# A change to a kernel

A Trainium2 kernel in raw Bass. Each change is traced through the code before it is run; then its result is given, and at the end why.

## The inputs

From the reference program:

~~~python
D_MODEL = 1024
BATCH = 1
SEQ = 256
DEPTH = 2
N_MIXERS = 2
N_RET_LAYERS = (DEPTH + 1) // 2
N_MLA_LAYERS = DEPTH // 2
DN_ALPHA = (2.0 * DEPTH) ** 0.25
DN_BETA = (8.0 * DEPTH) ** -0.25
LN_EPS = 1e-5
ROPE_BASE = 10000.0
RET_HEADS = 4
RET_DK = D_MODEL // RET_HEADS
RET_DV = 2 * RET_DK
RET_HK = RET_HEADS * RET_DK
RET_HV = RET_HEADS * RET_DV
RET_IN = 2 * RET_HK + 2 * RET_HV
RET_CHUNK = 128
MLA_HEADS = 8
MLA_NOPE = 128
MLA_ROPE = 64
MLA_VDIM = 128
MLA_Q_RANK = 384
MLA_KV_RANK = 256
MLA_IN = MLA_Q_RANK + MLA_KV_RANK + MLA_ROPE
MLA_QBLOCK = 128
PEER_HEADS = 8
PEER_NKEYS = 128
PEER_EXPERTS = PEER_NKEYS * PEER_NKEYS
PEER_DKEY = 256
PEER_HALF = PEER_DKEY // 2
PEER_TOPK = 16
PEER_TOKEN_BLOCK = 128
DEPTH_2 = 1
CHUNK = 64
QBLK = 128
MEM_LEN = 256
EPS = 1e-6
POOL_WIDTH = D_MODEL // 4
POOL_GROUPS = 4
POOL_GDIM = POOL_WIDTH // POOL_GROUPS
POOL_WINDOWS = (2, 4, 8, 16)
RWKV_WIDTH = D_MODEL // 4
RWKV_HEAD = 64
RWKV_HEADS = RWKV_WIDTH // RWKV_HEAD
def setup_inputs(seed=0):
    out = dict(first_inputs(seed))
    for name, value in second_inputs(seed + 1).items():
        if name != "x":
            out[name + "_2"] = value
    return out
def setup_inputs(seed=0):
    import zlib
    import numpy as np
    out = dict(_drawn_inputs(seed))
    spreads = {}
    factors = {'ret_gn_g': 8.0,
     'ret_gn_b': 7.889,
     'mla_q_norm': 8.0,
     'mla_kv_norm': 8.0,
     'mix_norm_g_2': 2.836,
     'pool_scale_2': 7.436,
     'rwkv_w2_2': 7.55,
     'rwkv_a0_2': 5.796,
     'rwkv_k_k_2': 6.921,
     'rwkv_k_a_2': 4.163,
     'rwkv_ln_w_2': 8.0,
     'rwkv_ln_b_2': 8.0,
     'diff_q_norm_2': 6.175,
     'diff_k_norm_2': 6.185,
     'diff_lk1_2': 4.37,
     'diff_lk2_2': 4.976,
     'diff_subln_2': 5.862,
     'xa_norm_g_2': 8.0,
     'mem_norm_g_2': 8.0,
     'xa_q_norm_2': 8.0,
     'xa_k_norm_2': 8.0,
     'ffn_norm_g_2': 12.47,
     'ffn_conv_b_2': 17.614}
    for name, (base, spread) in spreads.items():
        noise = np.random.default_rng([zlib.crc32(name.encode()), seed]).standard_normal(out[name].shape)
        drawn = base * np.exp(spread * noise) if base else spread * noise
        out[name] = __import__('jax').numpy.asarray(drawn.astype(out[name].dtype))
    for name, factor in factors.items():
        out[name] = (out[name] * factor).astype(out[name].dtype)
    return out
~~~

## The kernel

This version passes the check below. Parts that the changes do not touch are left out, as marked.

~~~python
from contextlib import ExitStack
import numpy as np
import concourse.bass as bass
from concourse import mybir
F32 = mybir.dt.float32
F32R = mybir.dt.float32r
I32 = mybir.dt.int32
U32 = mybir.dt.uint32
BF16 = mybir.dt.bfloat16
ALU = mybir.AluOpType
ACT = mybir.ActivationFunctionType
AX = mybir.AxisListType.X
P = 128
T = 256
TB = T // P
D = 1024
KD = D // P
BANK = 512
# ... lines 19 to 22 left out
ALPHA = 4.0 ** 0.25
# ... lines 24 to 30 left out
MLA_SCALE = float((NOPE + ROPE) ** -0.5)
PH, NK, TOPK = 8, 128, 16
# ... lines 33 to 62 left out
BY_ACT = ("ret_in0", "ret_in1", "ret_in2", "ret_in3", "ret_in4", "ret_in5", "ret_out",
# ... lines 64 to 66 left out
          "xa_wk_2", "xa_wq_2", "xa_wv_2", "xa_wo_2", "up0", "up1", "up2", "up3", "up4", "up5", "down")
# ... lines 68 to 78 left out
            "G1B", "U0", "ex3", "pT", "osq", "ort", "yrt", "mem0", "rT", "mem1"]
POOL_TOLD = ["pairs", "blank", "Qblank", "aoff1", "aoff2", "aoff3", "aoff4", "aoff5", "AB"]
NORMS = ("ln_mix_g", "ln_mix_b", "ln_ffn_g", "ln_ffn_b", "mix_norm_g_2", "xa_norm_g_2", "ffn_norm_g_2", "mem_norm_g_2")
# ... lines 82 to 87 stand in the diff
    return [(name, layer, k * P, P, ((c0, cols),)) for k in range(k_tiles)]
def weight_plan(phases):
    plan = []
    for phase in phases:
# ... lines 92 to 95 left out
        if phase.startswith("peer"):
# ... lines 97 to 99 left out
            plan.append((phase + "_u", [("u_turned", l, n, P, ((0, 1024),)) for n in range(NK)]))
            plan.append((phase + "_v", [("peer_v", l, n, P, ((0, 1024),)) for n in range(NK)]))
# ... lines 102 to 146 left out
    before = np.tile(np.concatenate([s < t, s <= t], 1).astype(np.float32), (2, 1))
# ... lines 148 to 153 left out
def columns(x):
    def cols(v, p):
# ... lines 156 to 182 left out
    def next(self):
        return self.mark(self.step)
    def mark(self, sem, by=1):
        n = self.counts.setdefault(id(sem), Count())
        self.last = (sem, n.up(by))
        return sem, by
# ... lines 189 to 193 left out
        self.served = served
# ... lines 195 to 213 left out
        self.base, self.at, self.end = base, start, start + size
# ... lines 215 to 226 left out
def build(nc, x, out, phases=PHASES):
    ctx = ExitStack()
    with ctx:
# ... lines 230 to 243 left out
        stats = lasting.take(4, 2, 6)
        mv = lasting.take(2, 2)
        var8 = lasting.take(8, 2)
        rstd = lasting.take(16)
# ... lines 248 to 284 left out
        def ps(b0, n, parts=P):
            return psum[0:parts, b0:b0 + n, :].rearrange("p a b -> p (a b)")
        ring_loaded = [sem(f"ring_loaded{n}") for n in range(RING)]
        chunks_done = sem("chunks_done")
        psum_for_vec, psum_for_act = sem("psum_for_vec"), sem("psum_for_act")
        vec_served, act_served = sem("vec_served"), sem("act_served")
        vec_for_act, act_for_vec = sem("vec_for_act"), sem("act_for_vec")
# ... lines 292 to 306 left out
        stored, out_ready = sem("stored"), sem("out_ready")
# ... lines 308 to 311 left out
        begin, end, n_chunks = {}, {}, 0
        for key, chunks in plan:
# ... lines 314 to 319 left out
        for key, chunks in plan:
# ... lines 321 to 337 left out
        def everywhere(ap, parts=P):
# ... lines 339 to 510 left out
        def _(sync):
# ... lines 512 to 518 left out
            def load(n, k, src):
                if n >= RING:
                    sync.wait_ge(*split_done(n - RING))
                cols = src.shape[-1] * (src.shape[1] if len(src.shape) == 3 else 1)
# ... lines 523 to 543 left out
            def mixer_params():
                sync.wait_ge(weights_ready, 2 * NK)
# ... lines 546 to 551 left out
            for key, chunks in plan:
                phase = key[:5]
                for i, (name, l, r0, k, runs) in enumerate(chunks):
                    if key.endswith("_v") and phase in experts_before:
                        if i < STORE_LAG:
                            keep_hidden(phase, NK - STORE_LAG + i)
                        fetch_hidden(phase, i)
                        src = x["peer_v"][l].rearrange("(i j) d -> i j d", j=NK)[i]
# ... lines 560 to 568 left out
                        sync.wait_ge(*pe_told.of("kT"))
                        sync.dma_start(A["mixers"]["mem"], x["mem_2"][0].rearrange("(b p) d -> p b d", p=P)).then_inc(mem_loaded, 16)
                    if key.endswith("_q1") and i == 3:
# ... lines 572 to 581 stand in the diff
            norms_at += len(norms.get(phase, []))
            loads[phase], norm_loads[phase] = 16 * at, 16 * norms_at
        @block.gpsimd
        def _(gp):
            own = Last(pool_step)
            def done():
                gp.wait_ge(*own.last)
            def pool_mixers(a):
# ... lines 590 to 593 left out
                gp.wait_ge(weights_ready, 2 * NK)
# ... lines 595 to 629 left out
            for phase in phases:
                if phase == "mla":
                    pool_mla(A[phase])
                if phase.startswith("peer"):
                    for n in range(begin[phase + "_u"], begin[phase + "_u"] + BY_POOL):
# ... lines 635 to 640 left out
        def _(pe):
            banks = Banks({"v": vec_served, "a": act_served})
            to_pe, act_to_pe = Count(), Count()
            def hold(bs):
                for who, served in banks.served.items():
                    owed = [banks.of[b][1] for b in bs if b in banks.of and banks.of[b][0] is served]
                    if owed:
                        pe.wait_ge(served, max(owed))
            def arrived(n):
                pe.wait_ge(*split_done(n))
            def parts(n):
                return ring_hi[:, n % SPLIT, :], ring_lo[:, n % SPLIT, :]
            def passes(o, a, b, first, last):
                for i, (p, q) in enumerate(((0, 0), (0, 1), (1, 0))):
                    mm = pe.matmul(o, a[p], b[q], start=(first and i == 0),
                                   stop=(last and i == 2), skip_group_check=True)
                return mm
# ... lines 658 to 670 stand in the diff
                        pe.wait_ge(vec_for_pe, to_pe.up())
                    if streamed and k % 2 == 0:
# ... lines 673 to 683 stand in the diff
                        for tb in range(TB):
                            for c in range(0, tiles, BANK):
                                todo.append((ps(b0 + 2 * tb + c // BANK, 1)[:, 0:min(BANK, tiles - c)],
                                             [v[:, tb * P:(tb + 1) * P] for v in act_],
                                             [v[:, c:min(c + BANK, tiles)] for v in w], True))
                    else:
                        for i in range(tiles):
                            todo.append((ps(b0 + i // 2, 1)[:, (i % 2) * T:(i % 2) * T + T],
                                         [v[:, i * P:(i + 1) * P] for v in w], act_, i % 2 == 0))
                    for i, (o, a, b, first) in enumerate(todo):
                        mm = passes(o, a, b, k == 0 and first, k == kk - 1)
# ... lines 695 to 702 stand in the diff
                for k in range(n_k):
                    for tb in range(TB):
                        mm = pe.transpose(ps(b0 + k // per, 1, k_rows)[:, (k % per) * T + tb * P:(k % per) * T + (tb + 1) * P],
                                          src(k, tb), ident)
                    if k == n_k // 2 - 1:
                        mm.then_inc(psum_for_vec, 1)
                mm.then_inc(psum_for_act if who == "va" else psum_for_vec, 1)
# ... lines 710 to 713 left out
            def stream_T(src, first=False, scaled=False, who="a"):
                hold(range(4))
                for tb in range(TB):
# ... lines 717 to 720 left out
                    for k in range(KD):
# ... lines 722 to 727 left out
                        if tb == TB - 1 and k % 2:
                            mm.then_inc(psum_for_act if who == "a" else psum_for_vec, 1)
# ... lines 730 to 735 left out
            def pe_retention(a):
# ... lines 737 to 756 left out
                mm.then_inc(psum_for_vec, 1)
                decayed = banks.lend(range(4, 8), "v")
                def heads(tb):
# ... lines 760 to 764 left out
                    mm.then_inc(psum_for_vec, 1)
# ... lines 766 to 791 left out
            def pe_peer(phase, a):
# ... lines 793 to 812 left out
                def hidden(i):
# ... lines 814 to 824 left out
                    mm.then_inc(chunks_done, 1)
                def turn_routes():
# ... lines 827 to 832 left out
                    mm.then_inc(psum_for_vec, 1)
# ... lines 834 to 847 left out
                for i in range(NK):
                    hidden(i)
                    if i == TURN_AFTER:
# ... lines 851 to 866 stand in the diff
                                           start=(i == 0 and w == 0), stop=(i == NK - 1 and w == 2), skip_group_check=True)
                    return mm
# ... lines 869 to 879 stand in the diff
            def pe_mla(a):
                hold(range(4, 8))
                panel("mla_in", hk, "tokens", 4, MLA_IN, streamed=True)
# ... lines 883 to 891 left out
                mm.then_inc(psum_for_vec, 1)
                pe.wait_ge(*banks.lend(range(3), "v"))
                toks = []
                for n in range(2):
                    b0 = 4 * (1 - n)
                    hold(range(b0, b0 + 3))
                    for k in range(3):
                        c = begin[f"mla_uq{n}"] + k
                        arrived(c)
                        w = [v[:, 0:768].rearrange("p (h e) -> p h e", h=4) for v in parts(c)]
# ... lines 902 to 909 left out
                        mm.then_inc(chunks_done, 1)
                    toks += [banks.lend([b0, b0 + 1], "a"), banks.lend([b0 + 2], "v")]
                for n in range(2):
                    b0 = 4 * (1 - n)
                    hold(range(b0, b0 + 4))
                    for k in range(2):
# ... lines 916 to 926 left out
                        mm.then_inc(chunks_done, 1)
# ... lines 928 to 938 left out
                for n in range(2):
                    hold(range(4 * n, 4 * n + 4))
                    for tb in range(TB):
# ... lines 942 to 948 left out
                        mm.then_inc(psum_for_vec, 1)
# ... lines 950 to 953 left out
                for n in range(2):
# ... lines 955 to 961 left out
                    mm.then_inc(psum_for_vec, 1)
# ... lines 963 to 1181 left out
            def pe_cross(a):
# ... lines 1183 to 1205 left out
                for tb in range(TB):
# ... lines 1207 to 1211 left out
                    mm.then_inc(psum_for_vec, 1)
# ... lines 1213 to 1220 left out
                mm.then_inc(psum_for_vec, 1)
# ... lines 1222 to 1269 left out
        def _(vec):
            own = Last(vec_step)
            psum_v, from_act = Count(), Count()
            def done():
                vec.wait_ge(*own.last)
# ... lines 1275 to 1281 left out
            def split_to(end_):
                while n_split.n < min(end_, n_chunks):
                    n = n_split.n
                    if n in pool_count:
                        n_split.up()
                        continue
                    k, wide = chunk_size[n]
                    if n in tile_count:
                        vec.wait_ge(tile_hi, tile_count[n])
                        lower(n % RING, n % SPLIT, split_count[n], k, wide)
                    else:
                        vec.wait_ge(ring_loaded[n % RING], 16 * (n // RING + 1))
                        if n >= SPLIT:
                            vec.wait_ge(chunks_done, n - SPLIT + 1)
                        round_to(ring_hi[0:k, n % SPLIT, 0:wide], ring[0:k, n % RING, 0:wide]).then_inc(chunk_hi, 1)
                        vec.wait_ge(chunk_hi, hi_count[n])
                        lower(n % RING, n % SPLIT, split_count[n], k, wide)
                    n_split.up()
            def more(k, key):
                split_to(min(n_split.n + k, end[key] + SPLIT))
            def panel_done(key):
                split_to(end[key] + SPLIT)
                vec.wait_ge(chunks_done, end[key])
            def moments(src, tb):
                for c in range(2):
                    vec.bn_stats(stats[:, 2 * tb + c, 0, :], src[:, tb, c * BANK:(c + 1) * BANK]).then_inc(*own.next())
                done()
                vec.bn_aggr(mv[:, tb, :], stats[:, 2 * tb:2 * tb + 2, 0, :]).then_inc(*own.next())
                done()
            def inverse_root(tb):
                r = rstd[:, tb:tb + 1]
# ... lines 1313 to 1315 left out
            def add_block(key, b0, tb, scale, mark):
                if tb == 0:
                    from_psum()
                else:
                    vec.wait_ge(chunks_done, end[key])
                if scale is None:
                    i = vec.tensor_tensor(h[:, tb, :], h[:, tb, :], ps(b0 + 2 * tb, 2), ALU.add)
# ... lines 1323 to 1338 stand in the diff
                inverse_root(1)
                yield 1
            def ln_stream(key, b0, phase, after):
                norm = A[phase]["norm"]
                for tb in ln_moments(key, b0):
                    vec.tensor_scalar(h[:, tb, :], h[:, tb, :], mv[:, tb, 0:1], rstd[:, tb:tb + 1],
                                      ALU.subtract, ALU.mult).then_inc(*own.mark(vec_for_pe))
                split_to(end[key] + 2)
                take_lows(FIRST_KEY[after])
                vec.wait_ge(norm_loaded, norm_loads[phase])
                for i, op in enumerate((ALU.mult, ALU.add)):
# ... lines 1350 to 1354 left out
            def ln_whole(key, b0, phase, after):
                norm = A[phase]["norm"]
                vec.memset(rstd[:, 15:16], RMS_EPS).then_inc(*own.next())
                vec.wait_ge(norm_loaded, norm_loads[phase])
                for tb in ln_moments(key, b0, between=lambda: turn_scale(0)):
                    vec.scalar_tensor_tensor(h[:, tb, :], h[:, tb, :], mv[:, tb, 0:1], norm[:, 0, :],
                                             ALU.subtract, ALU.mult).then_inc(*own.next())
                    done()
                    vec.scalar_tensor_tensor(h[:, tb, :], h[:, tb, :], rstd[:, tb:tb + 1], norm[:, 1, :],
                                             ALU.mult, ALU.add).then_inc(*own.mark(vec_for_act))
                    done()
                    if tb:
                        vec.tensor_copy(misc[:, 511:512], iota[:, 0:1]).then_inc(*own.mark(phase_done))
                        split_to(end[key] + 2)
                        turn_scale(1)
                take_lows(FIRST_KEY[after])
            def turn_scale(tb):
                r = rstd[:, 8 + tb:9 + tb]
                vec.wait_ge(act_for_vec, from_act.up())
                vec.reciprocal(r, r).then_inc(*own.next())
                done()
                vec.tensor_scalar(diag[:, tb, :], ident, r, None, ALU.mult).then_inc(*own.mark(vec_for_pe))
# ... lines 1377 to 1391 stand in the diff
                    vec.wait_ge(act_for_vec, from_act.up())
                    part = slice(2 * i, 2 * i + 2)
                    vec.tensor_tensor(hT[:, 1, part, :], turned_[:, part, :], hT[:, 0, part, :].bitcast(F32), ALU.subtract).then_inc(
# ... lines 1395 to 1397 left out
            def take_columns(ahead, g=None, b=None):
                for i in range(KD // 2):
                    from_psum()
                    for k in range(2 * i, 2 * i + 2):
                        src = ps(i, 1)[:, (k % 2) * T:(k % 2 + 1) * T]
                        if g is None:
                            op = vec.tensor_copy(full[:, k % 2, :], src)
                        elif b is None:
# ... lines 1406 to 1408 left out
                        op.then_inc(*(served() if k % 2 else own.next()))
# ... lines 1410 to 1417 left out
            def take_turned(dst, b0):
                vec.wait_ge(psum_for_vec, psum_v.up())
# ... lines 1420 to 1427 left out
            def feed(key, src, first=0):
                for k in range(first, end[key] - begin[key], 4):
                    if k >= KD:
                        split_to(begin[key] + k - 4 + SPLIT)
                        vec.wait_ge(chunks_done, begin[key] + k - 4)
# ... lines 1433 to 1438 left out
            def take_matrix(dst, b0=0):
                for i in range(2):
                    vec.wait_ge(psum_for_vec, psum_v.up())
                    take_split(dst[:, 0, 4 * i:4 * i + 4, :], dst[:, 1, 4 * i:4 * i + 4, :], b0 + 2 * i, 2)
            def reduced(dst, ang, turn, quarter):
                vec.tensor_scalar(turn, ang, 1.0 / (2 * np.pi), 0.25 if quarter else 0.0, ALU.mult, ALU.add).then_inc(*own.next())
# ... lines 1445 to 1458 left out
            def vec_retention(a, phase):
# ... lines 1460 to 1467 left out
                vec.tensor_copy(a["turn"], a["ang"]).then_inc(*own.mark(vec_for_act))
# ... lines 1469 to 1510 left out
                def normed(tb):
                    from_psum()
                    for hd in range(RET_HEADS):
                        vec.bn_stats(stats[:, hd, 0, :], ps(4 + hd, 1)).then_inc(*own.next())
                    done()
                    for hd in range(RET_HEADS):
                        vec.bn_aggr(var8[:, 4 * tb + hd, :], stats[:, hd, 0, :]).then_inc(*own.next())
                    done()
                    r = rstd[:, 4 * tb:4 * tb + 4]
                    vec.tensor_scalar(r, var8[:, 4 * tb:4 * tb + 4, 1], LN_EPS, None, ALU.add).then_inc(*own.mark(vec_for_act))
# ... lines 1521 to 1533 left out
                def gated(half, ahead):
                    cols = slice(1024 * half, 1024 * (half + 1))
                    vec.wait_ge(*silu_done[half])
                    for tb in range(TB):
                        y = a["y"][:, tb, cols]
                        vec.tensor_tensor(y, y, a["g"][:, tb, cols], ALU.mult).then_inc(*(own.mark(vec_for_pe) if tb else own.next()))
# ... lines 1540 to 1555 left out
                split_to(begin["ret_out"] + 6)
                turned(hT, 0)
                ln_stream("ret_out", 4, phase, "peer0")
            def rms_stream(src, dst, gain, loaded):
                for tb in range(TB):
                    for c in range(2):
                        vec.bn_stats(stats[:, 2 * tb + c, 0, :], src[:, tb, c * BANK:(c + 1) * BANK]).then_inc(*own.next())
                done()
                for tb in range(TB):
                    vec.bn_aggr(mv[:, tb, :], stats[:, 2 * tb:2 * tb + 2, 0, :]).then_inc(*own.next())
                done()
                r = rstd[:, 0:TB]
                vec.tensor_tensor(r, mv[:, :, 0], mv[:, :, 0], ALU.mult).then_inc(*own.next())
                done()
                vec.scalar_tensor_tensor(r, r, RMS_EPS, mv[:, :, 1], ALU.add, ALU.add).then_inc(*own.mark(vec_for_act))
# ... lines 1571 to 1575 left out
                done()
                for tb in range(TB):
                    vec.tensor_scalar(dst[:, tb, :], dst[:, tb, :], rstd[:, tb:tb + 1], None, ALU.mult).then_inc(
                        *(own.mark(vec_for_pe) if tb == TB - 1 else own.next()))
# ... lines 1580 to 1589 stand in the diff
                    vec.tensor_copy(misc[:, 511:512], iota[:, 0:1]).then_inc(*own.mark(phase_done))
                    done()
            def softmax(src, p, top, total, last):
# ... lines 1593 to 1595 left out
                vec.tensor_tensor(rows_, src, bcast(top, 2, T), ALU.subtract).then_inc(*own.mark(vec_for_act))
# ... lines 1597 to 1603 left out
            def served():
                return own.mark(vec_served)
            def from_psum():
                vec.wait_ge(psum_for_vec, psum_v.up())
            def rooted(v, scale, eps):
                vec.tensor_scalar(v, v, scale, eps, ALU.mult, ALU.add).then_inc(*own.mark(vec_for_act))
# ... lines 1610 to 1613 left out
            def vec_mla(a, phase):
                half = ROPE // 2
                split_to(end["mla_in"] + 2)
                vec.wait_ge(chunks_done, end["mla_in"])
# ... lines 1618 to 1620 left out
                vec.tensor_scalar(r[:, 2:4], r[:, 2:4], 1.0 / KV_RANK, LN_EPS, ALU.mult, ALU.add).then_inc(*own.mark(vec_for_act))
# ... lines 1622 to 1654 left out
                for i in range(2):
                    b0 = 4 * (1 - i)
                    panel_done(f"mla_ukv{i}")
                    vec.tensor_copy(a["v"][:, :, i * BANK:(i + 1) * BANK],
                                    ps(b0 + 2, 2).rearrange("p (b c) -> p b c", b=TB)).then_inc(*served())
                def tops(n, tb):
# ... lines 1661 to 1664 left out
                    vec.tensor_scalar(top, top, -MLA_SCALE, None, ALU.mult).then_inc(*own.mark(vec_for_act))
# ... lines 1666 to 1688 left out
            def vec_mixers(a):
                cols, zm, z = a["cols"], a["zm"], a["z"]
# ... lines 1691 to 1717 left out
                for hb in range(2):
                    vec.tensor_scalar(a["kk"][:, hb, :], k_[:, hb, :], cols[:, 2, hb:hb + 1], None, ALU.mult).then_inc(*own.next())
# ... lines 1720 to 1735 left out
                vec.tensor_tensor(a["kk"], a["kk"], a["kk2"], ALU.mult).then_inc(*own.next())
# ... lines 1737 to 1840 left out
                for b in range(1, LEVELS):
# ... lines 1842 to 1847 left out
                    for half, us in zip("AB", HALVES):
                        part = slice(us[0], us[-1] + 1)
# ... lines 1850 to 1931 left out
                def take_mem(half):
                    part = slice(4 * half, 4 * half + 4)
# ... lines 1934 to 1946 left out
            def vec_cross(a, phase):
# ... lines 1948 to 1964 left out
                vec.tensor_tensor(gain, gain, a["cols"][:, 1, :], ALU.mult).then_inc(*own.next())
# ... lines 1966 to 2012 left out
                for half in range(2):
                    part = slice(4 * half, 4 * half + 4)
# ... lines 2015 to 2063 left out
            def vec_peer(a, phase):
# ... lines 2065 to 2134 left out
                def take_routes():
                    rest = a["rest"]
                    vec.wait_ge(psum_for_vec, psum_v.up())
# ... lines 2138 to 2211 left out
        def _(act):
            own = Last(act_step)
            psum_a, from_vec = Count(), Count()
            def done():
                act.wait_ge(*own.last)
# ... lines 2217 to 2223 left out
            def hi_to(end_):
                while ahead.n < end_:
                    n = ahead.n
                    k, wide = chunk_size[n]
                    act.wait_ge(ring_loaded[n % RING], 16 * (n // RING + 1))
                    if n >= SPLIT:
                        act.wait_ge(chunks_done, n - SPLIT + 1)
                    act.activation(ring_hi[0:k, n % SPLIT, 0:wide], ring[0:k, n % RING, 0:wide], ACT.Copy).then_inc(tile_hi, 1)
                    ahead.up()
# ... lines 2233 to 2240 left out
            def root(v):
                act.wait_ge(vec_for_act, from_vec.up())
                act.activation(v, v, ACT.Sqrt).then_inc(*own.mark(act_for_vec))
            def mean_root(tb):
                act.wait_ge(vec_for_act, from_vec.up())
                r = rstd[:, 8 + tb:9 + tb]
                act.activation(A["mixers"]["zm"].rearrange("p a b -> p (a b)")[:, 0:D], h[:, tb, :], ACT.Square, accum_out=r).then_inc(*own.next())
                done()
                act.activation(r, r, ACT.Sqrt, scale=1.0 / D, bias=rstd[:, 15:16]).then_inc(*own.mark(act_for_vec))
            def columns_by_act(key, g, b=None):
                act.wait_ge(input_loaded, 32)
                for i in range(KD // 2):
                    act.wait_ge(psum_for_act, psum_a.up())
                    for k in range(2 * i, 2 * i + 2):
                        src = ps(i, 1)[:, (k % 2) * T:(k % 2 + 1) * T]
                        mark = own.mark(act_served) if k % 2 else own.next()
                        if b is None:
                            act.activation(turned_[:, k, :], src, ACT.Copy, scale=g[:, k:k + 1]).then_inc(*mark)
                        else:
                            act.activation(turned_[:, k, :], src, ACT.Identity, scale=g[:, k:k + 1], bias=b[:, k:k + 1]).then_inc(*mark)
                    done()
                    part = slice(2 * i, 2 * i + 2)
                    act.activation(hT[:, 0, part, :], turned_[:, part, :], ACT.Copy).then_inc(*own.mark(act_for_vec))
# ... lines 2264 to 2270 stand in the diff
                columns_by_act(after, g, b)
                hi_to(begin[after] + 8)
            def act_retention(a):
# ... lines 2274 to 2278 left out
                act.activation(lg, lg, ACT.Ln, scale=-1.0, bias=1.0).then_inc(*own.mark(act_for_vec))
                hi_to(SPLIT + 1)
                act.wait_ge(vec_for_act, from_vec.up())
# ... lines 2282 to 2284 left out
                act.wait_ge(vec_for_act, from_vec.up())
                dec = a["decay"].rearrange("p a b -> p (a b)")
                act.activation(dec, dec, ACT.Exp).then_inc(*own.mark(act_for_vec))
                for n, b0 in enumerate((4, 0, 0, 0)):
                    key = f"ret_in{n + 2}"
                    if n == 2:
                        hi_to(begin[key] + 6)
                        root(rstd[:, 0:4])
# ... lines 2293 to 2296 left out
                    act.wait_ge(chunks_done, end[key])
# ... lines 2298 to 2302 left out
            def in_place(v, func, **kw):
                act.wait_ge(vec_for_act, from_vec.up())
# ... lines 2305 to 2312 left out
            def act_mla(a):
                hi_to(end["mla_in"] + 2)
                act.wait_ge(chunks_done, end["mla_in"])
                for tb in range(TB):
                    for i, (c0, w) in enumerate(((0, Q_RANK), (Q_RANK, KV_RANK))):
                        act.activation(a["sq"][:, tb, c0:c0 + w], ps(4 + 2 * tb, 2)[:, c0:c0 + w], ACT.Square,
                                       accum_out=rstd[:, 2 * i + tb:2 * i + tb + 1]).then_inc(
                            *(own.mark(act_for_vec) if tb and i else own.next()))
                root(rstd[:, 0:4])
                for key, dst in (("mla_uq", "qnT"), ("mla_ukv", "knT")):
                    for n in range(2):
                        hi_to(end[f"{key}{n}"] + 2)
                        act.wait_ge(chunks_done, end[f"{key}{n}"])
# ... lines 2326 to 2330 left out
                for n in range(2):
                    for tb in range(TB):
                        act.wait_ge(vec_for_act, from_vec.up())
                        for i in range(4):
                            act.activation(a["p"][n][:, tb, i, :], ps(4 * n + 2 * tb + i // 2, 1)[:, (i % 2) * T:(i % 2 + 1) * T], ACT.Exp,
                                           scale=MLA_SCALE, bias=a["top"][:, n, tb, i:i + 1], accum_out=a["sum"][:, n, tb, i:i + 1]
# ... lines 2337 to 2340 left out
            def act_mixers(a):
# ... lines 2342 to 2358 left out
                def slots(n, b0, dst, name):
                    hi_to(end[f"slots{n}"] + 2)
                    act.wait_ge(chunks_done, end[f"slots{n}"])
# ... lines 2362 to 2373 left out
                for w, (dst, name) in enumerate((("sg", "lw"), ("a", "a"))):
                    for hb in range(2):
                        act.activation(a[dst][:, hb, :], ps(4 + w, 1)[:, hb * T:(hb + 1) * T], ACT.Sigmoid,
                                       bias=a["cols"][:, w, hb:hb + 1]).then_inc(*(tell(name) if hb else own.next()))
# ... lines 2378 to 2385 left out
                act.activation(flat(a["Pd"]), flat(a["L"]), ACT.Exp, scale=-DECAY).then_inc(*tell("Pd"))
                act.activation(flat(a["Pi"]), flat(a["L"]), ACT.Exp, scale=DECAY).then_inc(*tell("Pi"))
                from_vec_("Lp")
                act.activation(flat(a["Pp"]), flat(a["Pp"]), ACT.Exp, scale=-DECAY).then_inc(*tell("Pp"))
# ... lines 2390 to 2415 left out
                act.wait_ge(chunks_done, end["pool_in"])
                act.activation(a["pv"][:, :, 0:POOL_W], ps(1, 3).rearrange("p (b c) -> p b c", c=BANK)[:, 0::2, 0:POOL_W], ACT.Copy).then_inc(*tell("pl"))
# ... lines 2418 to 2469 left out
                def mem_half(half, b0):
                    from_pe(f"memT{half}")
                    gains_ = norm_col("mem_norm_g_2", 0)
                    for k in range(4 * half, 4 * half + 4):
                        act.activation(a["memT"][:, k, :], ps(b0 + k % 4 // 2, 1)[:, (k % 2) * T:(k % 2 + 1) * T], ACT.Copy,
                                       scale=gains_[:, k:k + 1]).then_inc(*own.next())
                    done()
                    part = slice(4 * half, 4 * half + 4)
                    act.activation(hTm[:, 0, part, :], a["memT"][:, part, :], ACT.Copy).then_inc(*tell(f"mem{half}"))
# ... lines 2479 to 2489 left out
            def act_cross(a):
# ... lines 2491 to 2498 left out
                act.wait_ge(chunks_done, end["xa_wk_2"])
# ... lines 2500 to 2507 left out
                for i in range(KD):
                    act.activation(a["kT"][:, i, :], ps(4 + i // 2, 1)[:, (i % 2) * T:(i % 2 + 1) * T], ACT.Copy,
                                   scale=a["cols"][:, 0, i % 2:i % 2 + 1]).then_inc(*(own.mark(act_served) if i == 7 else own.next()))
                hi_to(end["xa_wq_2"] + 2)
                act.wait_ge(chunks_done, end["xa_wq_2"])
# ... lines 2513 to 2521 left out
                act.wait_ge(vec_for_act, from_vec.up())
                qinv = a["qinv"].rearrange("p b h -> p (b h)")
                act.activation(qinv, qinv, ACT.Sqrt).then_inc(*own.mark(act_for_vec))
                act.wait_ge(vec_for_act, from_vec.up())
                for tb in range(TB):
                    for i in range(XH):
                        act.activation(a["p"][:, tb, i, :], ps(4 + 2 * tb + i // 2, 1)[:, (i % 2) * T:(i % 2 + 1) * T], ACT.Exp,
                                       scale=a["qinv"][:, tb, i:i + 1], bias=a["top"][:, tb, i:i + 1], accum_out=a["sum"][:, tb, i:i + 1]
# ... lines 2530 to 2534 left out
                act.wait_ge(chunks_done, end["xa_wv_2"])
                act.activation(a["v"][:, 0, :], ps(0, 2), ACT.Copy).then_inc(*own.mark(act_served))
                hi_to(end["xa_wv_2"] + 3)
                for half in range(2):
                    act.wait_ge(psum_for_act, psum_a.up())
# ... lines 2540 to 2547 stand in the diff
                    w = min(4, FF_TILES - 4 * n)
                    hi_to(end[f"up{n}"] + 4)
                    act.wait_ge(vec_for_act, from_vec.up())
                    v = a["conv"][:, n % 2, 0:w, :].rearrange("p a b -> p (a b)")
                    act.activation(v, v, ACT.Gelu).then_inc(*own.mark(act_for_vec))
                hi_to(end["down"])
            def act_peer(a, phase):
                first_u, first_v = begin[phase + "_u"], begin[phase + "_v"]
                d0, base, G = experts_before[phase], gates_before[phase], a["G"]
                def round_tile(n):
                    act.wait_ge(ring_loaded[n % RING], 16 * (n // RING + 1))
                    act.wait_ge(chunks_done, n - SPLIT + 1)
# ... lines 2560 to 2568 left out
                def hidden(i):
                    if i >= 3:
                        act.wait_ge(hid_stored[i % 3], stored_by(d0, i - 3))
                    act.wait_ge(chunks_done, first_u + i + 1)
                    act.activation(hid[:, i % 3, :], ps(HIDDEN_BANKS[i % 4], 1)[:, 0:T], ACT.Gelu).then_inc(gelu_done, 1)
                def weigh(i):
                    act.wait_ge(multiplied, d0 + i + 1)
                    if i >= 3:
                        act.wait_ge(chunks_done, first_v + i - 2)
# ... lines 2578 to 2580 left out
                act.wait_ge(chunks_done, end[phase + "_q1"])
# ... lines 2582 to 2588 left out
                for i in range(2 * NK):
                    if i + 3 < 2 * NK:
                        round_tile(first_u + i + 3)
                    if i < NK:
# ... lines 2593 to 2597 left out
                    if 0 <= i + 3 - NK < NK:
                        weigh(i + 3 - NK)
                    if i == NK + 24:
                        act.wait_ge(weights_ready, d0 + 16)
                        load_params(phase)
                    if i == ANGLES_AT + 2 and phase == "peer0":
                        mla = A["mla"]
                        act.wait_ge(vec_for_act, from_vec.up())
                        act.activation(mla["cos"], mla["cos"], ACT.Sin).then_inc(*own.next())
                        act.activation(mla["sin"], mla["sin"], ACT.Sin).then_inc(*own.mark(act_for_vec))
                ahead.n = end[phase + "_v"]
                if phase == "peer0":
# ... lines 2610 to 2617 stand in the diff
                if n:
                    act.wait_ge(phase_done, n)
                if not phase.startswith("peer"):
# ... lines 2621 to 2650 left out
~~~

## The check

Each version is built for the chip and then run in the instruction-level simulator with its race detector on. The run must end, and the outputs must be finite and agree with the reference within bounds. A version can fail by a data race, a semaphore race, a deadlock, NaN or inf, wrong values, a read of memory that it has not written, or a refusal by the build. The simulator fills memory that was never written with NaN and refuses most reads of bytes that still belong to an earlier tile. The race detector takes semaphore waits and drains, with what follows from them, as order. Queue order serves between TensorE's matmuls and transposes, except in the row-tile case below; on another engine it does not order a compute instruction's write after an earlier compute instruction's read, whatever the distance. It also counts as data races, when nothing orders them, two engines on one PSUM bank and 32-partition quadrant, reads included; two matmuls from different row tiles of one tiling mode into one bank and quadrant; and two Pool instructions in which different Q7 cores both read or both write the same 16 partitions, the cores being counted from each operand's start partition. A wait on an engine's compute instruction covers its earlier compute instructions. Most reads of SBUF or PSUM bytes last written under another tensor's name are refused, padding included.

## Change 1, to the kernel above

~~~diff
--- before.py
+++ after.py
@@ -82,6 +82,7 @@
 FIRST_KEY = {"retention": "ret_in0", "peer0": "peer0_q0", "mla": "mla_in", "peer1": "peer1_q0", "mixers": "slots0",
              "cross": "xa_wk_2", "ffn": "up0"}
 LAST_KEY = ("mix_out",)
+QUARTERS = ((0, 0), (0, 1), (1, 0), (1, 1))
 BY_BLOCK = {"ret_out": 3, "mla_out": 3, "xa_wo_2": 3, "down": 3}
 PHASES = ("retention", "peer0", "mla", "peer1", "mixers", "cross", "ffn")
 def rows(name, layer, k_tiles, c0, cols):
@@ -572,10 +573,11 @@
                         load_keys(phase)
                     if key.endswith("_u") and i >= STORE_LAG:
                         keep_hidden(phase, i - STORE_LAG)
-            for tb in range(TB):
-                sync.wait_ge(out_ready, tb + 1)
-                sync.dma_start(out[0, tb * P:(tb + 1) * P, :], h[:, tb, :]).then_inc(stored, 16)
-            sync.wait_ge(stored, 16 * TB)
+            for n, (tb, c) in enumerate(QUARTERS):
+                sync.wait_ge(out_ready, n + 1)
+                cols = slice(c * BANK, (c + 1) * BANK)
+                sync.dma_start(out[0, tb * P:(tb + 1) * P, cols], h[:, tb, cols]).then_inc(stored, 16)
+            sync.wait_ge(stored, 16 * len(QUARTERS))
         loads, norm_loads, at, norms_at = {}, {}, 0, 0
         for phase in phases:
             at += len(params.get(phase, []))
@@ -658,13 +660,10 @@
             def panel(key, lhs, form, b0, tiles, fed=None, streamed=False, between=None):
                 kk = end[key] - begin[key]
                 tail = kk - BY_BLOCK.get(key, 0)
-                def block_of(k, tb):
-                    n, act_ = begin[key] + k, lhs(k)
-                    for c in range(0, tiles, BANK):
-                        mm = passes(ps(b0 + 2 * tb + c // BANK, 1), [v[:, tb * P:(tb + 1) * P] for v in act_],
-                                    [v[:, c:c + BANK] for v in parts(n)], k == 0, k == kk - 1)
-                    return mm
-                for k in range(kk):
+                def quarter(k, tb, c):
+                    return passes(ps(b0 + 2 * tb + c, 1), [v[:, tb * P:(tb + 1) * P] for v in lhs(k)],
+                                  [v[:, c * BANK:(c + 1) * BANK] for v in parts(begin[key] + k)], k == 0, k == kk - 1)
+                for k in range(tail):
                     if between is not None:
                         between(k)
                     if fed is not None and k >= fed and k % 4 == 0:
@@ -673,11 +672,6 @@
                         pe.wait_ge(vec_for_pe, to_pe.up())
                     n = begin[key] + k
                     arrived(n)
-                    if k >= tail:
-                        mm = block_of(k, 0)
-                        if k == kk - 1:
-                            mm.then_inc(psum_for_vec, 1)
-                        continue
                     w, act_ = parts(n), lhs(k)
                     todo = []
                     if form == "tokens":
@@ -695,8 +689,15 @@
                         if key in LAST_KEY and k == kk - 1 and i == len(todo) // 2 - 1:
                             mm.then_inc(psum_for_vec, 1)
                     mm.then_inc(chunks_done, 1)
-                for k in range(tail, kk):
-                    block_of(k, 1).then_inc(chunks_done, 1)
+                for tb, c in QUARTERS if tail < kk else ():
+                    for k in range(tail, kk):
+                        if tb == 0 and c == 0:
+                            arrived(begin[key] + k)
+                        mm = quarter(k, tb, c)
+                        if tb and c:
+                            mm.then_inc(chunks_done, 1)
+                    if not (tb and c):
+                        mm.then_inc(psum_for_vec, 1)
             def transpose_in(src, n_k, k_rows=P, b0=0, who="vv"):
                 per = BANK // T
                 nb = n_k // per
@@ -851,16 +852,16 @@
                         turn_routes()
                     for g in group_after.get(i, []):
                         gates(g)
-                def output(i, tb):
+                def output(i, tb, cs=(0, 1)):
                     buf, v = i % 3, parts(v0 + i)
-                    if tb == 0:
+                    if tb == 0 and 0 in cs:
                         arrived(v0 + i)
                         pe.wait_ge(weights_ready, d0 + i + 1)
                     if i == 0:
                         hold([2 * tb, 2 * tb + 1])
                     if i == 0 and tb == 1:
                         pe.wait_ge(gelu_done, d0 + NK)
-                    for c in range(2):
+                    for c in cs:
                         for w, (p, q) in enumerate(((0, 0), (0, 1), (1, 0))):
                             mm = pe.matmul(ps(2 * tb + c, 1), tile_w[:, buf, p, tb * P:(tb + 1) * P],
                                            v[q][:, c * BANK:(c + 1) * BANK],
@@ -869,11 +870,13 @@
                 for i in range(NK - 3):
                     output(i, 0)
                     output(i, 1).then_inc(chunks_done, 1)
-                for i in range(NK - 3, NK):
-                    mm = output(i, 0)
-                mm.then_inc(psum_for_vec, 1)
-                for i in range(NK - 3, NK):
-                    output(i, 1).then_inc(chunks_done, 1)
+                for tb, c in QUARTERS:
+                    for i in range(NK - 3, NK):
+                        mm = output(i, tb, (c,))
+                        if tb and c:
+                            mm.then_inc(chunks_done, 1)
+                    if not (tb and c):
+                        mm.then_inc(psum_for_vec, 1)
                 banks.lend(range(4), "v")
             def turn_p(p, b0):
                 return transpose_in(lambda k, tb: p[:, tb, k // TB, (k % TB) * P:(k % TB + 1) * P], 8, b0=b0, who="va")
@@ -1323,16 +1326,30 @@
                 else:
                     i = vec.scalar_tensor_tensor(h[:, tb, :], h[:, tb, :], scale, ps(b0 + 2 * tb, 2), ALU.mult, ALU.add)
                 i.then_inc(*mark())
+            def add_quarter(key, b0, tb, c, scale, mark):
+                if tb and c:
+                    vec.wait_ge(chunks_done, end[key])
+                else:
+                    from_psum()
+                part = h[:, tb, c * BANK:(c + 1) * BANK]
+                if scale is None:
+                    i = vec.tensor_tensor(part, part, ps(b0 + 2 * tb + c, 1), ALU.add)
+                else:
+                    i = vec.scalar_tensor_tensor(part, part, scale, ps(b0 + 2 * tb + c, 1), ALU.mult, ALU.add)
+                i.then_inc(*mark())
             def ln_moments(key, b0, between=None):
                 split_to(end[key])
                 for tb in range(TB):
                     if tb:
-                        split_to(end[key] + 1)
                         inverse_root(0)
                         yield 0
-                    add_block(key, b0, tb, ALPHA, served if tb else own.next)
-                    done()
-                    moments(h, tb)
+                    for c in range(2):
+                        add_quarter(key, b0, tb, c, ALPHA, served if tb and c else own.next)
+                        done()
+                        vec.bn_stats(stats[:, 2 * tb + c, 0, :], h[:, tb, c * BANK:(c + 1) * BANK]).then_inc(*own.next())
+                    done()
+                    vec.bn_aggr(mv[:, tb, :], stats[:, 2 * tb:2 * tb + 2, 0, :]).then_inc(*own.next())
+                    done()
                     vec.tensor_scalar(rstd[:, tb:tb + 1], mv[:, tb, 1:2], LN_EPS, None, ALU.add).then_inc(*own.mark(vec_for_act))
                 if between is not None:
                     between()
@@ -1377,15 +1394,15 @@
             def rms_turned(key, b0, after):
                 split_to(end[key])
                 vec.memset(rstd[:, 15:16], RMS_EPS).then_inc(*own.next())
-                add_block(key, b0, 0, None, lambda: own.mark(vec_for_act))
-                split_to(end[key] + 1)
-                add_block(key, b0, 1, None, served)
+                for tb, c in QUARTERS:
+                    add_quarter(key, b0, tb, c, None, served if tb and c else (lambda: own.mark(vec_for_act)) if c else own.next)
                 done()
                 vec.tensor_copy(misc[:, 510:511], iota[:, 0:1]).then_inc(*own.mark(vec_for_act))
                 vec.tensor_copy(misc[:, 511:512], iota[:, 0:1]).then_inc(*own.mark(phase_done))
                 turn_scale(0)
+                split_to(end[key] + 1)
+                turn_scale(1)
                 split_to(end[key] + 2)
-                turn_scale(1)
                 take_lows(after)
             def take_lows(ahead):
                 for i in range(KD // 2):
@@ -1580,10 +1597,11 @@
                 done()
             def add_stream(key, b0):
                 split_to(end[key] + SPLIT - 1)
-                for tb in range(TB):
-                    if key == "down":
-                        add_block(key, b0, tb, None, lambda: own.mark(out_ready))
-                    else:
+                if key == "down":
+                    for tb, c in QUARTERS:
+                        add_quarter(key, b0, tb, c, None, lambda: own.mark(out_ready))
+                else:
+                    for tb in range(TB):
                         add_block(key, b0, tb, None, served if tb else own.next)
                 done()
                 if key != "down":
@@ -2264,7 +2282,6 @@
                     if i:
                         hi_to(begin[key] + i + 2)
             def border(key, after, g, b):
-                hi_to(end[key] + 1)
                 root(rstd[:, 0:1])
                 hi_to(end[key] + 2)
                 root(rstd[:, 1:2])
@@ -2540,8 +2557,8 @@
                     act.activation(hT[:, 0, 4 * half:4 * half + 4, :], ps(4 + 2 * half, 2).rearrange("p (k t) -> p k t", t=T),
                                    ACT.Copy).then_inc(*own.mark(act_for_vec))
                 for tb in range(TB):
+                    mean_root(tb)
                     hi_to(end["xa_wo_2"] + 1 + tb)
-                    mean_root(tb)
                 columns_by_act("up0", norm_col("ffn_norm_g_2", 0))
             def act_ffn(a):
                 for n in range(6):
@@ -2610,8 +2627,8 @@
                     border("peer0_v", "mla_in", *gains["peer0"])
                 else:
                     for tb in range(TB):
+                        root(rstd[:, tb:tb + 1])
                         hi_to(begin["slots0"] + 1 + tb)
-                        root(rstd[:, tb:tb + 1])
                         mean_root(tb)
                     columns_by_act("slots0", norm_col("mix_norm_g_2", 0))
             for n, phase in enumerate(phases):
~~~

### Trace

1. Hunks in order.
 - `QUARTERS` is a new constant.
 - sync: four stores of [128, 512] behind `out_ready` 1..4, with `stored` 64.
 - `panel`: `block_of` becomes `quarter`. The main loop stops at `tail`, and a quarter-by-quarter tail gives three `psum_for_vec` increments.
 - `pe_peer`: `output` takes `cs`, with a tail by quarters on banks 0..3.
 - vec: `add_quarter` is new. `ln_moments`, `rms_turned` and `add_stream("down")` use it, and some `split_to` calls move.
 - act: `border` loses `hi_to(end+1)`. `mean_root` and `root` come before `hi_to` in the cross and peer1 endings.

2. Increment counts. In the panel tail, (0,0), (0,1) and (1,0) each end in `mm.then_inc(psum_for_vec, 1)`. In (1,1) each of the three k ends in `chunks_done`. `add_quarter` calls `from_psum()` for the first three and `vec.wait_ge(chunks_done, end[key])` for the last. The counts are 3 and 3. The keys using it are ret_out, mla_out, xa_wo_2 and down (in BY_BLOCK) and the peer `_v` panels (own tail). mix_out stays on `add_block` with its LAST_KEY increment.

3. PSUM banks. Take b0=4. Quarter (0,0) ends with bank 4 complete, and vec reads `ps(4,1)` while PE writes bank 5, then 6, then 7. Does any earlier quarter still write bank 4? All k below tail were issued before it, and matmuls complete in program order as the Trainium skill's TensorE page says, so the increment on the last k covers them. The vec read and the PE write are always in different banks. The quarter's start is `k == 0`, never true in a tail, and stop falls at kk-1. For peers, `start` needs i==0, which lies in the main loop.

4. Peer tail. i = 125, 126, 127 for each quarter. `if tb == 0 and 0 in cs` puts `arrived` and `weights_ready` into the (0,0) pass, before all later reads. Buffers i%3 = 2, 0, 1 hold three distinct tiles. No `chunks_done` is raised until (1,1), so neither split slots nor tile_w buffers are reused early. The last chunks_done is 128 chunks in all: 125 + 3.

5. Removed loop trips. For k >= tail, `between(k)` and both `vec_for_pe` waits are gone. Which trips had one?
 - ret_out: kk=16, tail=13. The k%4 waits fall at 12 or below, so none is lost.
 - mla_out and xa_wo_2: kk=8 (1024 rows), tail=5. k%4 gives 4, kept. A streamed panel would lose 6, but their inputs come from attention outputs, and the call lines are left out.
 - down: six up panels with `min(4, FF_TILES - 4 * n)` give FF_TILES 21..24. The min suggests 21 to 23, so k=20 falls in the tail, and if down is fed that wait is lost.

6. Is down's read of tiles 20.. then unordered? `feed` has the branch `if k >= KD`, which suits a panel longer than 8. At k=20 it runs `split_to(begin[key] + 16 + SPLIT)` and waits chunks_done begin+16, and only then writes the tiles. Later vec work splits the remaining chunks. PE still does `arrived(begin[key] + k)` in quarter (0,0). If SPLIT is 4, chunks below begin+20 are split before the write, and chunk 20 is lowered by vec after it. `arrived(begin+20)` then waits on a later vec instruction, which covers the feed's writes. If SPLIT is larger, chunk 20 may be split earlier and the order is gone.

7. What SPLIT is. Its line is left out. The maximal look-aheads `hi_to(end[f"up{n}"] + 4)` before the Gelu wait, and the old `hi_to(end+1)` ahead of root 0 with three chunks held (needs chunks_done end+1-SPLIT = end-3), fit SPLIT=4. That is inference, not a printed value. Down is the last PE panel, so a skipped `to_pe.up()` disturbs no later count. The question stays partly open but leans to closed.

8. Deadlock in `ln_stream`. vec: `split_to(end)` needs chunks_done up to end-4 with SPLIT 4, and PE gives end-3 before the tail. vec marks stats 0; act does root 0, then `hi_to(end+2)`, needing chunks_done end-2, raised in quarter (1,1), which waits on nothing of act or vec beyond arrived chunks. vec takes `inverse_root(0)`, the second half and its mark; act does root 1. vec's `split_to(end+2)` finds tile_hi raised. No cycle forms.

9. Peer1 into `ln_whole`. act: root 0, hi_to(slots0+1), mean_root 0, root 1, hi_to(+2), mean_root 1. vec marks stats 0, block 0, stats 1, block 1, the same order of four `vec_for_act` waits. `turn_scale(0)` follows mean_root 0, before root 1's result is taken. vec's `split_to(end+2)` needs act's hi_to(+2), which precedes mean_root 1 and, with SPLIT 4, needs only chunks_done end-2. It closes.

10. `rms_turned`. Marks are own.next, vec_for_act, own.next, served. The conditional parses so that (1,0) gives own.next. Act's mean_root 0 waits the (0,1) mark, which covers (0,0). mean_root 1 waits the misc copy after `done()`. vec then: turn_scale 0, split_to(end+1) after act's hi_to(end+1), turn_scale 1 after mean_root 1, split_to(end+2) after act's hi_to(end+2). Orders match pairwise.

11. `ln_moments` on vec. Each `add_quarter` is followed by `done()` before `bn_stats` reads that half. The bn_stats is followed by an add on the other half, with different bytes. `done()` precedes `bn_aggr`, and another `done()` precedes the rstd op. The stats indices 2tb+c are those of the old `moments`. Values are unchanged.

12. Stores. Each down quarter marks `out_ready`, vec completes them in order, and sync waits n+1 before reading exactly that half of `h`. Four DMAs bring `stored` to 64, the value waited. The sources and DRAM targets are disjoint. PSUM operands: one per vec op, fp32, legal.

13. Weighing. No certain fault appears. The riskiest place is the lost `vec_for_pe` wait at k=20 of down, closed by `arrived(begin[key] + k)` if vec splits chunk 20 after feeding tile 20. Otherwise it would be a data race on the fed operand. The forecast is a pass, with that race as the main alternative.

Verdict before the run: it passes the check (chance of passing: 70 in 100).

### Result

The version deadlocked.

~~~text
DeadlockException: Deadlock detected!
simulate(): machine quiescent with 65 timeline(s) still parked — deadlock:
  core 0 I-166: parked on SemWait { wait: SyncWait { sync_type: semaphore, id: 131, ant_name: Some("chunk_split"), wait_mode: sem_ge_imm, wait_value: Some(51), wait_reg: None }, receive_overhead_ns: 0 }
  core 0 I-21293: parked on SemWait { wait: SyncWait { sync_type: semaphore, id: 130, ant_name: Some("tile_hi"), wait_mode: sem_ge_imm, wait_value: Some(51), wait_reg: None }, receive_overhead_ns: 7 }
  core 0 I-26176: parked on SemWait { wait: SyncWait { sync_type: semaphore, id: 108, ant_name: Some("vec_for_act"), wait_mode: sem_ge_imm, wait_value: Some(5), wait_reg: None }, receive_overhead_ns: 8 }
[cut]
~~~

## Trying a fix

The printed part of the message has one party waiting for `chunk_split` 51, one for `tile_hi` 51 and another for `vec_for_act` 5; the rest is cut. Likely vec waits in a split and act in the first `root` of `border`. Six `ret_in` panels of 8 chunks end at 48, so the 51st rounded tile is chunk 50, inside `ret_out`. The removed `hi_to(end[key] + 1)` also rounded the rest of that panel. Now act waits for the mark that `ln_moments` makes only after `split_to(end[key])`, which needs act's tiles. In `act_cross`, `mean_root(0)` likewise moved before any printed rounding of `xa_wo_2`. A repair must round up to `end` before both waits; `+ 1` would ask for a later chunk's slot. Peer endings already set `ahead.n` to `end`.

~~~diff
--- before.py
+++ after.py
@@ -2283,4 +2283,5 @@
                         hi_to(begin[key] + i + 2)
             def border(key, after, g, b):
+                hi_to(end[key])
                 root(rstd[:, 0:1])
                 hi_to(end[key] + 2)
@@ -2557,4 +2558,5 @@
                     act.activation(hT[:, 0, 4 * half:4 * half + 4, :], ps(4 + 2 * half, 2).rearrange("p (k t) -> p k t", t=T),
                                    ACT.Copy).then_inc(*own.mark(act_for_vec))
+                hi_to(end["xa_wo_2"])
                 for tb in range(TB):
                     mean_root(tb)
~~~

Act now rounds every tile of the closing panel before it waits for vec's statistics or block. Each added call asks for one chunk less than the call at that place in the passing kernel, so it adds no stronger wait, and after peer phases it does nothing. The deadlock may have hidden a later fault: the dropped `vec_for_pe` wait in `down`, or a left-out user of `between`. Both look less likely than a pass. Chance of passing: 82 in 100.

The patched version passed the check.

The run confirms that rounding up to `end` first clears the deadlock; the patched version was not run on a chip. The patch cures the fault. It keeps the quarters and the later look-aheads behind the waits. The `xa_wo_2` hunk was not tested alone. If `ret_out` begins at chunk 48, chunk 50 is already asked for by `split_to(begin["ret_out"] + 6)` in `vec_retention`, before `ln_stream`. VectorE then likely stops no later than there, ahead of the `split_to(end[key])` that the try names; the added rounding serves both calls. Eight-chunk panels rest on left-out lines, and "before any printed rounding of `xa_wo_2`" is false: `hi_to(end["xa_wv_2"] + 3)` likely rounds its first three chunks.

## Why change 1 failed

The rule comes from the code: `split_to` runs `vec.wait_ge(tile_hi, tile_count[n])` for each chunk that ScalarE rounds and it lowers itself, so ScalarE may not wait for a later VectorE mark until it has rounded them. `hi_to(end[key] + 1)` ahead of the root protected this before. A chip would hang as well: the Trainium skill's page on debugging hangs names unsatisfiable semaphore waits as a cause.

The trace in hindsight. Step 8 went wrong. It wrote "`split_to(end)` needs chunks_done up to end-4" and then let VectorE mark its statistics, without asking who had rounded the chunks up to `end`. It looked at `tile_hi` only for `split_to(end+2)`, so its "No cycle forms" is false, and step 13's "No certain fault appears" repeats the error.

Step 10's "Orders match pairwise" leaves out the first pair, `split_to(end[key])` in `rms_turned` against ScalarE's rounding of `xa_wo_2`. The last look-ahead printed before `mean_root(tb)` is `hi_to(end["xa_wv_2"] + 3)`, likely short of that panel's end.

Step 9's result stands on firmer ground, since `act_peer` sets `ahead.n = end[phase + "_v"]` first. The possible race at `down` in steps 5 to 7 was no fault in the run: the patched version leaves those PE lines as they are and passes the race detector.

To carry over. When a look-ahead call such as `hi_to` is removed or moved behind a cross-engine wait, check that nothing it produced is needed by the other engine before that engine signals. Include the rounding semaphore as well as the chunk-release one.
